# A change to a kernel

A Trainium2 kernel in Tile. Each change is traced through the code before it is run; then its result is given, and at the end why.

## The inputs

From the reference program:

~~~python
D_MODEL = 1024
BATCH = 1
SEQ = 256
DEPTH = 2
HEAD_DIM = 64
H_SB = 4
H_FOX = 4
H_MLA = 4
H_DIL = 4
N_HEADS_OUT = H_SB + H_FOX + H_MLA + H_DIL
D_MIX = N_HEADS_OUT * HEAD_DIM
Q_BLOCK = 128
ROPE_THETA = 10000.0
MLA_Q_LORA = 256
MLA_KV_LORA = 128
MLA_NOPE = 64
MLA_ROPE = 32
MLA_V = HEAD_DIM
DIL_BRANCHES = ((128, 1), (512, 4), (2048, 16))
N_BR = len(DIL_BRANCHES)
N_SB = 3 * H_SB * HEAD_DIM
N_FOX = 3 * H_FOX * HEAD_DIM + H_FOX
N_MLA = MLA_Q_LORA + MLA_KV_LORA + MLA_ROPE
N_DIL = 3 * N_BR * H_DIL * HEAD_DIM
N_IN = N_SB + N_FOX + N_MLA + N_DIL
N_GROUPS = 4
EXPERTS_PER_GROUP = 4
N_EXPERTS = N_GROUPS * EXPERTS_PER_GROUP
TOP_K = 2
D_EXPERT = 512
MOE_BLOCK = 256
LN_EPS = 1e-5
RMS_EPS = 1e-6
D_FF = ((8 * D_MODEL // 3 + 127) // 128) * 128
FFN_HALF = 0.5
N_SUB = 3
ML_HEADS = 4
ML_QK = D_MODEL // 2
ML_V = D_MODEL
ML_DK = ML_QK // ML_HEADS
ML_DV = ML_V // ML_HEADS
ML_CHUNK = 64
ML_IN = 2 * ML_QK + 2 * ML_V + 2 * ML_HEADS
MB_EXPAND = 2
MB_GROUPS = 4
def setup_inputs(seed=0):
    out = dict(first_inputs(seed))
    for name, value in second_inputs(seed + 1).items():
        if name != "x":
            out[name + "_2"] = value
    return out
def setup_inputs(seed=0):
    import zlib
    import numpy as np
    out = dict(_drawn_inputs(seed))
    spreads = {}
    factors = {'b_forget': 3.361,
     'g_cq': 7.152,
     'g_ckv': 5.346,
     'g_head': 4.293,
     'b_group': 8.0,
     'b_expert': 8.0,
     'mb_conv_b_2': 8.0,
     'mb_D_2': 3.714}
    for name, (base, spread) in spreads.items():
        noise = np.random.default_rng([zlib.crc32(name.encode()), seed]).standard_normal(out[name].shape)
        drawn = base * np.exp(spread * noise) if base else spread * noise
        out[name] = __import__('jax').numpy.asarray(drawn.astype(out[name].dtype))
    for name, factor in factors.items():
        out[name] = (out[name] * factor).astype(out[name].dtype)
    return out
~~~

## The kernel

This version passes the check below. Parts that the changes do not touch are left out, as marked.

~~~python
import math
from collections import deque
from contextlib import ExitStack
import numpy as np
import ml_dtypes
import concourse.bass as bass
import concourse.tile as tile
from concourse import mybir
F32 = mybir.dt.float32
F32R = mybir.dt.float32r
BF16 = mybir.dt.bfloat16
I32 = mybir.dt.int32
AF = mybir.ActivationFunctionType
OP = mybir.AluOpType
AX = mybir.AxisListType
PSUM = bass.MemoryType.PSUM
P = 128
NEG = -1e30
D = 1024
KT = 8
DFF = 2816
# ... lines 22 to 27 stand in the diff
LN_EPS = 1e-5
EPS = 1e-6
def _consts():
    i = np.arange(P)
    f, fo = [], {}
    def addf(name, a):
        a = np.asarray(a, np.float32).reshape(P, -1)
        fo[name] = (sum(x.shape[1] for x in f), a.shape[1])
        f.append(a)
# ... lines 37 to 39 left out
    addf("triu1", np.concatenate([triu, np.ones((P, P))], 1))
    addf("ntriu1", -np.concatenate([triu, np.ones((P, P))], 1))
    addf("iota4m", np.broadcast_to(np.arange(4) - 4.0, (P, 4)))
    addf("iota16m", np.broadcast_to(np.arange(16) - 16.0, (P, 16)))
    addf("iota", np.broadcast_to(np.arange(128.0), (P, 128)))
    pos = np.arange(256, dtype=np.float32)
    for name, half in (("dil", 32), ("mla", 16)):
        inv = np.float32(10000.0) ** (-np.arange(half, dtype=np.float32) / np.float32(half))
        ang = pos[:, None] * inv.astype(np.float32)[None, :]
        c, s = np.cos(ang), np.sin(ang)
        cc = np.concatenate([c, c], 1).reshape(2, P, 2 * half).transpose(1, 0, 2)
        ss = np.concatenate([-s, s], 1).reshape(2, P, 2 * half).transpose(1, 0, 2)
# ... lines 52 to 57 left out
    def addb(name, a):
        a = np.asarray(a, np.float32).reshape(P, -1)
        bo[name] = (sum(x.shape[1] for x in b), a.shape[1])
        b.append(a)
# ... lines 62 to 74 left out
class Bank:
    def __init__(self, k, t):
        self.k, self.t, self.started = k, t, False
    def mm(self, out, lhsT, rhs, stop=False):
        self.k.nc.tensor.matmul(out, lhsT, rhs, start=not self.started, stop=stop)
        self.started = True
    def add(self, out, lhsT, rhs):
        self.k.nc.tensor.matmul(out, lhsT, rhs, start=False, stop=True, skip_group_check=True)
    def mm3(self, out, l, r, stop=False):
        self.mm(out, l[0], r[0])
        self.mm(out, l[1], r[0])
        self.mm(out, l[0], r[1], stop)
class K:
    def __init__(self, ctx, tc, A):
        self.tc, self.nc, self.A = tc, tc.nc, A
# ... lines 90 to 92 left out
        self.cp = pool("cp", bufs=1)
        self.sm = pool("sm", bufs=8)
        self.up = pool("up", bufs=1)
        self.free = {UNIT: deque("u%d" % i for i in range(N_UNIT)), HALF: deque("h%d" % i for i in range(N_HALF))}
        self.held = {}
# ... lines 98 to 103 left out
        self.X = [None, None]
# ... lines 105 to 110 left out
        self.F = lambda n: cf[:, _FO[n][0]:_FO[n][0] + _FO[n][1]]
        self.B = lambda n: cb[:, _BO[n][0]:_BO[n][0] + _BO[n][1]]
        self.ones, self.negones = self.F("triu1")[:, P:], self.F("ntriu1")[:, P:]
# ... lines 114 to 118 left out
    def take(self, shape, name, dt=F32):
        n = math.prod(shape)
        size = HALF if n <= HALF else UNIT
        tag = self.free[size].popleft()
        v = self.up.tile([P, size], dt, name=name, tag=tag)[:, :n]
        if len(shape) == 2:
            v = v.rearrange("p (a b) -> p a b", a=shape[0])
        elif len(shape) == 3:
            v = v.rearrange("p (a b c) -> p a b c", a=shape[0], b=shape[1])
        self.held[id(v)] = (v, size, tag)
        return v
    def give(self, *vs):
        for v in vs:
            if isinstance(v, (list, tuple)):
                self.give(*v)
            elif id(v) in self.held:
                _, size, tag = self.held.pop(id(v))
                self.free[size].append(tag)
    def mm(self, out, lhsT, rhs, start=True, stop=True):
        self.nc.tensor.matmul(out, lhsT, rhs, start=start, stop=stop)
    def tr(self, out, in_):
        n = in_.shape[0]
        self.nc.tensor.transpose(out, in_, self.ident[:n, :n])
    def bank(self, pool, tag, name="ps"):
        return pool.tile([P, 512], F32, name=name, tag=tag)
    def ps_mm(self):
        return self.bank(self.pmm, "mm")
    def ps_tr(self):
        return self.bank(self.ptr, "tr")
    def ps_acc(self):
        return self.bank(self.pacc, "acc")
# ... lines 150 to 153 left out
    def small(self, n, dt=F32, tag=None, bufs=8):
        return self.sm.tile([P, n], dt, name="sm%d" % n, tag=tag or "sm%d" % n, bufs=bufs)
    def copy(self, out, in_, eng=None):
        if eng is None:
            self.evq ^= 1
            eng = "v" if self.evq else "s"
        (self.nc.vector.tensor_copy if eng == "v" else self.nc.scalar.copy)(out, in_)
    def rstd(self, ss, scale, eps, n=1):
# ... lines 162 to 176 left out
    def load_w(self, src, kt, n):
        h0 = min(kt, 1024 // n)
        while kt % h0:
            h0 -= 1
        src = src.rearrange("(k p) n -> p k n", p=P)
        def piece(k0):
            w = self.take([h0, n], "w")
            self.nc.sync.dma_start(w, src[:, k0:k0 + h0])
            return w
        return [(k0, h0, lambda k0=k0: piece(k0)) for k0 in range(0, kt, h0)]
    def split(self, k0, h, load, scale=None):
# ... lines 188 to 209 left out
    def xk(self, xT, k, t=None):
        s = slice(0, 256) if t is None else slice(t * P, (t + 1) * P)
        return [x[k // 4][:, k % 4, s] for x in xT]
    def rows_t(self, sp, xT, out, t, first=True, last=True):
        kt = sp[-1][0] + sp[-1][1]
        for k0, h, hi, lo in sp:
            for k in range(h):
                self.mm3(out, self.xk(xT, k0 + k, t), (hi[:, k], lo[:, k]), first and k0 + k == 0, last and k0 + k == kt - 1)
    def dense_rows(self, w, xT, outs):
        kt = w[-1][0] + w[-1][1]
        for k0, h, hi, lo in self.pieces(w):
# ... lines 221 to 223 left out
    def acc_t(self, sp, xT, acc, t, first=True, last=True):
        kb, ke = sp[0][0], sp[-1][0] + sp[-1][1]
        for k0, h, hi, lo in sp:
            for k in range(h):
                for n in range(2):
                    ns = slice(n * 512, (n + 1) * 512)
                    self.mm3(acc[t][n], self.xk(xT, k0 + k, t), (hi[:, k, ns], lo[:, k, ns]), first and k0 + k == kb, last and k0 + k == ke - 1)
    def dense_cols(self, w, blocks, xT):
        kt = w[-1][0] + w[-1][1]
        last = {id(b): i for i, (b, *_) in enumerate(blocks)}
        for k0, h, hi, lo in self.pieces(w):
# ... lines 235 to 237 left out
    def new_xT(self, kt=KT):
        return [[self.take([4, 256], n, F32R) for _ in range(0, kt, 4)] for n in ("xTh", "xTl")]
    def make_xT(self, rows, t, xT, kt=KT, r=None, k0=0, mod=None, bank=None):
        nc = self.nc
        d = self.ident if r is None else self.diag(r)
        for g in range(0, kt, 4):
# ... lines 244 to 253 left out
            if mod is not None:
                src = self.take([4, P], "xTm")
                for j in range(m):
# ... lines 257 to 259 left out
                    else:
                        nc.scalar.activation(src[:, j], ps[:, j], AF.Identity, bias=b, scale=a)
                ps = src[:, :m]
            nc.scalar.copy(h, ps)
            nc.vector.tensor_sub(l, ps, h.bitcast(F32))
            if mod is not None:
                self.give(src)
    def load_params(self):
        nc, A, cp = self.nc, self.A, self.cp
# ... lines 269 to 288 left out
        cols = cp.tile([P, 128 + 96 + 144], F32, name="cols")
        ps = self.ps_tr()
        self.tr(ps[:, :128], r1)
        self.tr(ps[:, 128:224], r2[:96])
        nc.vector.tensor_scalar(cols[:, :48], ps[:, :48], D ** 0.5, None, OP.mult)
        nc.vector.tensor_copy(cols[:, 48:224], ps[:, 48:224])
        ps = self.ps_tr()
        for l in range(2):
            r = self.take([P], "r3")
            nc.sync.dma_start(r[:72], A["ada_b_2"][l].rearrange("(k p) -> k p", p=P))
            self.tr(ps[:, l * 72:(l + 1) * 72], r[:72])
            self.give(r)
        nc.vector.tensor_copy(cols[:, 224:368], ps[:, :144])
        self.cv["ada_b"] = (224, 144)
# ... lines 303 to 309 stand in the diff
            ("b_forget", 8, A["b_forget"].rearrange("l h -> (l h)")),
            ("b_gate", 8, A["ml_b_gate_2"].rearrange("l h -> (l h)")),
# ... lines 312 to 333 stand in the diff
    def rowv(self, name, i=0, n=None):
        o, m = self.rv[name]
        return self.rows[:, o + i:o + i + (n or m - i)]
    def bcast(self, ap):
        b = self.take([D], "bc")
        self.nc.sync.dma_start(b, ap.unsqueeze(0).to_broadcast([P, D]))
        return b
    def log1p_exp(self, pairs):
# ... lines 342 to 344 left out
        with self.tc.issue_after(i.ins):
            for o, _ in pairs:
                i = act(o, o, AF.Exp, scale=-1.0)
        with self.tc.issue_after(i.ins):
            for o, _ in pairs:
                act(o, o, AF.Ln, bias=1.0)
    def mixing(self, l, xT, done):
        nc, A = self.nc, self.A
        V = nc.vector
        win = A["w_in"][l]
        ts = [slice(0, P), slice(P, 256)]
        take, give = self.take, self.give
# ... lines 357 to 369 left out
        def evac_z(dst, ps, scale):
            for s in range(2):
                nc.scalar.mul(dst[64 * s:64 * s + 64, s::2, :], ps[64 * s:64 * s + 64], scale)
# ... lines 373 to 386 left out
        def softmax_pv(ss, vs, t, hs, hb, po, pov):
# ... lines 388 to 395 left out
            for i, s in enumerate(ss):
# ... lines 397 to 400 left out
                pt = self.ps_tr()
# ... lines 402 to 411 left out
        def attend(scores, vs, h0, n=1):
# ... lines 413 to 445 left out
        def mla_low():
# ... lines 447 to 457 left out
        def mla_norm():
            if self.cols is None:
                self.load_params()
            for t in range(2):
# ... lines 462 to 470 left out
                pt = self.ps_tr().rearrange("p (j q) -> p j q", j=4)
# ... lines 472 to 476 left out
        def sb_qk():
# ... lines 478 to 494 left out
        def sb_v_fox_q():
# ... lines 496 to 499 left out
        def fox_kv():
# ... lines 501 to 503 left out
        def sb_attention():
            sqT, skT, lf = self.sqT, self.skT, self.lf
            k0, k1 = [Bank(self, self.ps_acc()) for _ in range(2)], Bank(self, self.ps_acc())
# ... lines 507 to 534 left out
            ws = []
# ... lines 536 to 549 left out
        def mla_up():
            self.qmT, self.kmT, self.vm = z4("qmT"), z4("kmT"), vrows()
            for t in range(2):
# ... lines 553 to 566 left out
                for src, dst, sc in ((q, self.qmT, 96.0 ** -0.5), (k, self.kmT, None)):
                    pt = self.ps_tr().rearrange("p (j q) -> p j q", j=4)
# ... lines 569 to 584 left out
        def fox_attention():
            def scores(bks, ss, t, hs, hb):
                nk = P * (t + 1)
                bk, s = bks[0], ss[0]
# ... lines 589 to 600 left out
        def dil_qk(c):
# ... lines 602 to 608 left out
            for t in range(2):
                r = t2("dr")
                rope(r.rearrange("p (h d) -> p h d", h=8), ps[t].rearrange("p (h d) -> p h d", h=8), t, 8, 32, "dil")
                pt = self.ps_tr().rearrange("p (j q) -> p j q", j=4)
# ... lines 613 to 621 left out
        def dil_v(c):
            if c == 0:
                self.dv = [vrows() for _ in range(3)]
            n = 256 if c else 512
            w = self.load_w(win[:, 3492 + 512 * c:3492 + 512 * c + n], KT, n)
            ps = [self.ps_mm()[:, :n] for _ in range(2)]
            self.dense_rows(w, xT, ps)
            for t in range(2):
                for i in range(n // 256):
                    nc.scalar.copy(self.dv[2 * c + i][:, t, :, :64], heads(ps[t][:, i * 256:(i + 1) * 256]))
        def dil_attention():
            def scores(bks, ss, t, hs, hb):
                nk = P * (t + 1)
                for i in range(3):
                    for j in range(hb):
                        bks[i].mm(ss[i][:, j], self.dq[i][:, hs + j, ts[t]], self.dk[i][:, (hs + j) // 2, :nk])
                    msk = self.B("dil")[:, i * 256 + 256 - nk:i * 256 + 256]
                    bks[i].mm(ss[i], self.identb, msk[:, None, :].to_broadcast([P, hb, nk]), True)
            yield from attend(scores, self.dv, 12, 3)
            give(self.dq, self.dk, self.dv)
            yield
        def project(h0):
            sp = self.splits(self.load_w(A["w_out"][l][64 * h0:64 * h0 + 256], 2, D), self.col("g_head", 8 * l + h0 // 2, 2))
            for t in range(2):
                for n in range(2):
                    p = self.ps_mm()
                    for k, _, hi, lo in sp:
                        ns = slice(n * 512, (n + 1) * 512)
                        self.mm3(p, self.xk(oT, h0 // 2 + k, t), (hi[:, 0, ns], lo[:, 0, ns]), k == 0, k == 1)
                    x = self.X[t][:, n * 512:(n + 1) * 512]
                    if t in added:
                        V.tensor_add(x, x, p)
                    else:
                        V.scalar_tensor_tensor(x, x, ALPHA, p, OP.mult, OP.add)
# ... lines 656 to 659 left out
                    done(t)
                if t == 0:
                    yield
            if added[1] == 4:
                give(oT)
            yield
# ... lines 666 to 672 stand in the diff
            elif c in dense:
                dense[c]()
            elif c in "012":
                dil_qk(int(c))
            elif c in "34":
# ... lines 678 to 680 left out
    def mixed(self, w, xT, rv, bv, outs_v, c0, bc, outs_c):
        kt = w[-1][0] + w[-1][1]
        for k0, h, hi, lo in self.pieces(w):
            for k in range(h):
                kk = k0 + k
                for b in range(2):
                    c = c0 + b * P
# ... lines 688 to 697 stand in the diff
        for n in range(2):
            nc.vector.bn_stats(st[:, 6 * n:6 * n + 6], s[:, n * 512:(n + 1) * 512])
# ... lines 700 to 836 stand in the diff
            return h
        def down(p, h):
            pt = self.ps_tr()
            for j in range(4):
                self.tr(pt[:, j * P:(j + 1) * P], h[:, j * P:(j + 1) * P])
# ... lines 842 to 851 stand in the diff
                give(w)
            give(hT)
            for n in range(2):
# ... lines 855 to 904 stand in the diff
                    V.tensor_mul(tm2, oh, pos[:, t])
                    V.tensor_reduce(pe, tm2, AX.X, OP.add)
                    V.tensor_sub(pe, pe, b1)
                    V.tensor_mul(tm2, oh, G[:, t])
                    V.tensor_reduce(ge, tm2, AX.X, OP.add)
                    Dt, dg = t_(P, "Dt%d" % t), t_(P, "dg%d" % t)
                    V.tensor_scalar(Dt, self.F("iota"), pe, None, OP.is_equal)
                    V.tensor_scalar(dg, Dt, ge, None, OP.mult)
                    Ds.append(Dt)
# ... lines 914 to 925 stand in the diff
                    for k0, hh, load in w:
                        wt = load()
                        for k in range(hh):
                            self.mm(ps, xo[:, k0 + k], wt[:, k], k0 + k == 0, k0 + k == KT - 1)
                        self.give(wt)
                    hp.append(ps)
                self.give(xo)
                h = self.take([512], "ho")
                nc.scalar.activation(h, hp[0], AF.Silu)
                V.tensor_mul(h, h, hp[1])
                pt = self.ps_tr()
                for j in range(4):
                    self.tr(pt[:, j * P:(j + 1) * P], h[:, j * P:(j + 1) * P])
                self.give(h)
# ... lines 940 to 962 stand in the diff
                key, it = self.ada_its[0]
                self.tc.cur_priority += LATE
                next(it)
                self.tc.cur_priority -= LATE
                if key in self.mods:
# ... lines 968 to 970 left out
    def ada_steps(self, key):
        nc, A = self.nc, self.A
        i, s = divmod(key, 3)
        ca = self.cact
        cols = self.cp.tile([P, 24], F32, name="modc", tag="modc%d" % key)
        def sums(c, acc):
            ps = self.ps_tr()
            for j in range(4):
                self.mm(ps[:, j:j + 1], acc[:, j * P:(j + 1) * P], self.ones[:, 0:1])
            self.give(acc)
# ... lines 981 to 985 left out
            elif c >= 4:
                nc.vector.tensor_scalar(o, o, (1.0 if s == 1 else 0.5) * D ** 0.5, None, OP.mult)
        prev = None
        for c in range(7):
            if prev is not None:
                sums(c - 1, prev)
            if c < 6:
                c0 = s * 3 * D + c * 512
                src = A["ada_w_2"][i][:, c0:c0 + 512].rearrange("(k p) n -> p k n", p=P)
                prev = self.take([512], "adac")
                for k0 in range(0, KT, 2):
                    wt = self.take([2, 512], "adaw")
                    nc.sync.dma_start(wt, src[:, k0:k0 + 2])
                    for k in range(2):
                        cc = ca[:, k0 + k:k0 + k + 1]
                        if k0 + k == 0:
                            nc.vector.tensor_scalar(prev, wt[:, k], cc, None, OP.mult)
                        else:
                            nc.vector.scalar_tensor_tensor(prev, wt[:, k], cc, prev, OP.mult, OP.add)
# ... lines 1005 to 1022 left out
        ss = self.small(2, tag="ss2")
# ... lines 1024 to 1030 left out
        self.make_xT(self.X[t], t, xT, r=r, mod=(mod[:, :8], mod[:, 8:16]), bank=self.ps_tr if t else self.ps_mm)
# ... lines 1032 to 1045 left out
    def ffn(self, xT, i, j, done):
        nc, A = self.nc, self.A
        w1, w3, w2 = A["ffn_w1_2"][i, j], A["ffn_w3_2"][i, j], A["ffn_w2_2"][i, j]
        acc = self.new_acc()
# ... lines 1050 to 1077 left out
        def up(c):
            n = chunks[c][1]
            ps = [self.ps_mm()[:, :n] for _ in range(2)]
            self.dense_rows(W1(c), xT, ps)
            g = [silu(p, n) for p in ps]
            ps = [self.ps_mm()[:, :n] for _ in range(2)]
            self.dense_rows(W3(c), xT, ps)
            gT = new_gT()
            for t in range(2):
                gate(g[t], ps[t], n, t, gT)
            return gT
        def down(c, gT):
            for sp in self.pieces(W2(c)):
                for t in range(2):
                    self.acc_t([sp], gT, acc, t, c == 0 and sp[0] == 0, False)
            self.give(gT)
# ... lines 1094 to 1113 left out
    def mlstm(self, xT, done):
        nc, A = self.nc, self.A
        V = nc.vector
        win = A["ml_w_in_2"][0]
        ts = [slice(0, P), slice(P, 256)]
        take, give = self.take, self.give
        T = lambda shape, name: self.sm.tile([P] + shape, F32, name=name, tag=name, bufs=1)
# ... lines 1121 to 1131 left out
        ps = [self.ps_mm()[:, :8] for _ in range(2)]
# ... lines 1133 to 1162 left out
        nc.scalar.activation(EM, EM, AF.Exp, scale=-1.0)
# ... lines 1164 to 1183 left out
        for h in range(4):
            bk = Bank(self, self.ps_acc())
# ... lines 1186 to 1213 left out
        hT = self.new_xT()
        sp = [self.splits(self.load_w(win[:, 2048 + c * 512:2560 + c * 512], KT, 512)) for c in range(2)]
        for t in range(2):
            for c in range(2):
                p = self.ps_mm()
                self.rows_t(sp[c], xT, p, t)
                og = take([512], "og")
# ... lines 1221 to 1227 left out
        acc = self.new_acc()
# ... lines 1229 to 1234 left out
    def mamba(self, xT, done):
        nc, A = self.nc, self.A
        V = nc.vector
        win = A["mb_w_in_2"][0]
        ts = [slice(0, P), slice(P, 256)]
        take, give = self.take, self.give
        T = lambda shape, name, bufs=1: self.sm.tile([P] + shape, F32, name=name, tag=name, bufs=bufs)
# ... lines 1242 to 1253 left out
        ps = [self.ps_mm()[:, :32] for _ in range(2)]
# ... lines 1255 to 1290 left out
        BT, CT = take([4, 256], "BT"), take([4, 256], "CT")
# ... lines 1292 to 1296 left out
        pt = self.ps_tr().rearrange("p (g n) -> p g n", g=4)
# ... lines 1298 to 1300 left out
        for t in range(2):
            pt = self.ps_tr().rearrange("p (g n) -> p g n", g=4)
# ... lines 1303 to 1306 left out
        def x_rows(g):
# ... lines 1308 to 1310 left out
            for t in range(2):
                pt = self.ps_tr()
# ... lines 1313 to 1374 left out
        for g in range(4):
            nxt = x_rows(g + 1) if g < 3 else None
            ys = scan(g, xr)
            if g:
                zs.append(z_rows(g))
            gate(g, ys, zs[g])
            xr = nxt
        give(CT, Br, CB, xT)
        acc = self.new_acc()
        w = self.load_w(A["mb_w_out_2"][0], 2 * KT, D)
        for sp in self.pieces(w[:KT], self.col("mb_norm")):
            for t in range(2):
                self.acc_t([sp], yT, acc, t, sp[0] == 0, False)
        sp = self.splits(w[KT:], self.col("mb_norm"))
        for t in range(2):
            self.acc_t(sp, yT, acc, t, False, True)
            if t:
                give(sp, yT)
            done(t, acc)
    def store_x(self, out):
        for t in range(2):
            self.nc.sync.dma_start(out[0, t * P:(t + 1) * P], self.X[t])
def emit(tc, A, out, upto=99, start=0):
    with ExitStack() as ctx:
# ... lines 1399 to 1402 left out
        def next_xT(n, t):
# ... lines 1404 to 1407 left out
            if n < 4:
                k.make_xT(k.X[t], t, box["xT"])
# ... lines 1410 to 1412 left out
        for m in host:
            if m < start:
                k.modulate([i for i in host[m] if i + 4 >= start])
                k.tick(99)
        for n in range(start, min(10, upto)):
            k.modulate(host.get(n, []))
            if n == start:
# ... lines 1420 to 1429 stand in the diff
            elif n < 4:
                k.moe(n // 2, lambda t, n=n: next_xT(n + 1, t))
            else:
                i, s = divmod(n - 4, 3)
                def sub_done(t, acc, n=n):
                    k.sub_post(acc, t)
                    next_xT(n + 1, t)
                    if n == 9:
                        nc = tc.nc
                        nc.sync.dma_start(out[0, t * P:(t + 1) * P], k.X[t])
# ... lines 1440 to 1445 left out
            k.tick(99)
        if min(10, upto) < 10:
            k.store_x(out)
_INS = ['x', 'w_in', 'b_forget', 'g_cq', 'g_ckv', 'w_uq', 'w_ukv', 'g_head', 'w_out', 'ln1_g', 'ln1_b', 'w_group',
        'b_group', 'w_expert', 'b_expert', 'w1', 'w3', 'w2', 'ln2_g', 'ln2_b', 'c_2', 'ada_w_2', 'ada_b_2',
# ... lines 1451 to 1453 left out
def kernel(**inputs):
# ... lines 1455 to 1457 left out
    arrays, A = {}, {}
    host = {n: np.ascontiguousarray(inputs[n]) for n in _INS}
    host["const_f"], host["const_b"] = _CF, _CB
    for name, a in host.items():
        arrays["in_%s_dram" % name] = a
        A[name] = nc.dram_tensor("in_%s_dram" % name, a.shape, mybir.dt.from_np(a.dtype), kind="ExternalInput").ap()
# ... lines 1464 to 1468 left out
~~~

## The check

Each version is built for the chip and then run in the instruction-level simulator with its race detector on. The run must end, and the outputs must be finite and agree with the reference within bounds. A version can fail by a data race, a semaphore race, a deadlock, NaN or inf, wrong values, a read of memory that it has not written, or a refusal by the build. The simulator fills memory that was never written with NaN and refuses most reads of bytes that still belong to an earlier tile. Tile gives a tile its slot at its first write; tiles of one tag take their slots in the order in which the code first writes them, while other ready work may be reordered; a deadlock over slots is found when the kernel is built.

## Change 1, to the kernel above

~~~diff
--- before.py
+++ after.py
@@ -22,6 +22,8 @@
 ALPHA = (2.0 * 2) ** 0.25
 UNIT, HALF = 1028, 520
 LATE = 100
+KEEP = 14
+OVER_AT = 5
 XORDER = [6, 7, 0, 1, 2, 3, 4, 5]
 MIXORDER = "0l1n234DqDtvDdtukdtSStsFsxtFtFMfMfmMm"
 N_UNIT, N_HALF = 36, 16
@@ -303,7 +305,7 @@
         self.cols = cols
         self.cact = cp.tile([P, 8], F32, name="cact")
         nc.scalar.activation(self.cact, self.col("c"), AF.Silu)
-        row = self.take([112], "row")
+        row = self.take([152], "row")
         o = 0
         self.rv = {}
         for name, n, ap in (
@@ -312,22 +314,24 @@
             ("dt_bias", 32, A["mb_dt_bias_2"].rearrange("l h -> (l h)")),
             ("A_log", 32, A["mb_A_log_2"].rearrange("l h -> (l h)")),
             ("mb_D", 32, A["mb_D_2"].rearrange("l h -> (l h)")),
+            ("route0", 4, A["b_group"][0]),
+            ("", 16, A["b_expert"][0]),
+            ("route1", 4, A["b_group"][1]),
+            ("", 16, A["b_expert"][1]),
         ):
             nc.sync.dma_start(row[0:1, o:o + n], ap.unsqueeze(0))
             self.rv[name] = (o, n)
             o += n
-        rows = cp.tile([P, 112], F32, name="rowsb")
+        rows = cp.tile([P, 152], F32, name="rowsb")
         nc.gpsimd.partition_broadcast(rows, row[0:1])
         self.rows = rows
         self.give(r1, r2, row)
         self.router = []
         for l in range(2):
             wr = cp.tile([P, KT, 20], F32, name="wr%d" % l)
-            br = cp.tile([20, 1], F32, name="br%d" % l)
             for a, b, n in ((0, 4, "group"), (4, 20, "expert")):
                 nc.sync.dma_start(wr[:, :, a:b], A["w_" + n][l].rearrange("(k p) n -> p k n", p=P))
-                nc.sync.dma_start(br[a:b], A["b_" + n][l].unsqueeze(1))
-            self.router.append((wr, br))
+            self.router.append(wr)
     def col(self, name, i=0, n=None):
         o, m = self.cv[name]
         return self.cols[:, o + i:o + i + (n or m - i)]
@@ -666,7 +670,8 @@
         added = {}
         steps = {"S": sb_attention(), "M": mla_attention(), "F": fox_attention(), "D": dil_attention(),
                  "s": project(0), "f": project(4), "m": project(8), "d": project(12)}
-        dense = {"l": mla_low, "q": sb_qk, "v": sb_v_fox_q, "k": fox_kv, "n": mla_norm, "u": mla_up, "t": self.tick}
+        dense = {"l": mla_low, "q": sb_qk, "v": sb_v_fox_q, "k": fox_kv, "n": mla_norm, "u": mla_up, "t": self.tick,
+                 "w": lambda: self.prefetch(KEEP)}
         for c in MIXORDER:
             if c in steps:
                 next(steps[c])
@@ -688,10 +693,6 @@
                     bc.mm3(outs_c[b], (hi[:, k, c:c + P], lo[:, k, c:c + P]), self.xk(xT, kk), kk == kt - 1 and b == 1)
                 for t in range(2):
                     bv.mm3(outs_v[t], self.xk(xT, kk, t), (hi[:, k, rv[0]:rv[1]], lo[:, k, rv[0]:rv[1]]), kk == kt - 1 and t == 1)
-    def residual(self, acc, t, out):
-        for n in range(2):
-            ns = slice(n * 512, (n + 1) * 512)
-            self.nc.vector.scalar_tensor_tensor(out[:, ns], self.X[t][:, ns], ALPHA, acc[t][n], OP.mult, OP.add)
     def layernorm(self, s, g, b):
         nc = self.nc
         st = self.small(12, tag="bns")
@@ -700,137 +701,133 @@
         mv = self.small(2, tag="bna")
         nc.vector.bn_aggr(mv, st)
         r = self.rstd(mv[:, 1:2], 1.0, LN_EPS)
-        nc.vector.scalar_tensor_tensor(s, s, mv[:, 0:1], g, OP.subtract, OP.mult)
-        nc.vector.scalar_tensor_tensor(s, s, r, b, OP.mult, OP.add)
+        for n in range(2):
+            ns = slice(n * 512, (n + 1) * 512)
+            nc.vector.scalar_tensor_tensor(s[:, ns], s[:, ns], mv[:, 0:1], g[:, ns], OP.subtract, OP.mult)
+        for n in range(2):
+            ns = slice(n * 512, (n + 1) * 512)
+            nc.vector.scalar_tensor_tensor(s[:, ns], s[:, ns], r, b[:, ns], OP.mult, OP.add)
+    def experts(self, l):
+        A = self.A
+        for p in range(8):
+            for name, kt, n in (("w1", KT, 512), ("w3", KT, 512), ("w2", 4, D)):
+                for pair in zip(*(self.load_w(A[name][l, 2 * p + c], kt, n) for c in range(2))):
+                    for _, _, load in pair:
+                        yield load()
+    def prefetch(self, keep):
+        while len(self.free[UNIT]) > keep:
+            self.ahead.append(next(self.stream))
+    def weight(self):
+        return self.ahead.popleft() if self.ahead else next(self.stream)
+    def route(self, l, t):
+        nc = self.nc
+        V = nc.vector
+        take, give = self.take, self.give
+        if t == 0:
+            T = lambda shape, name, dt=F32: self.sm.tile([P] + shape, dt, name=name, tag=name, bufs=1)
+            self.G, self.pos, self.Ab, self.Ds = T([2, 16], "G"), T([2, 16], "pos"), T([2, 16], "Ab", BF16), []
+        G, pos, Ab = self.G, self.pos, self.Ab
+        xT = [take([4, P], "xTf") for g in range(2)]
+        for g in range(2):
+            ps = self.ps_tr().rearrange("p (j q) -> p j q", j=4)
+            for j in range(4):
+                self.tr(ps[:, j], self.X[t][:, (4 * g + j) * P:(4 * g + j + 1) * P])
+            self.copy(xT[g], ps, "vs"[g])
+        pl = self.ps_tr()[:, :20]
+        for k in range(KT):
+            self.mm(pl, xT[k // 4][:, k % 4], self.router[l][:, k], k == 0, k == KT - 1)
+        give(xT)
+        sm = lambda n, name: self.small(n, tag="rt" + name, bufs=2)
+        L = sm(20, "L")
+        V.tensor_tensor(L, pl, self.rowv("route%d" % l, 0, 20), OP.add)
+        four = lambda a: a.rearrange("p (g e) -> p g e", e=4)
+        wide = lambda a: a[:, :, None].to_broadcast([P, a.shape[1], 4])
+        i4 = self.F("iota4m")[:, None, :]
+        def first_max(v, n, name):
+            m, oh, i = sm(n, name + "m"), sm(4 * n, name + "h"), sm(n, name + "i")
+            V.tensor_reduce(m, four(v), AX.X, OP.max)
+            V.tensor_tensor(four(oh), four(v), wide(m), OP.is_equal)
+            V.tensor_tensor(four(oh), four(oh), i4.to_broadcast([P, n, 4]), OP.mult)
+            V.tensor_reduce(i, four(oh), AX.X, OP.min)
+            V.tensor_tensor(four(oh), wide(i), i4.to_broadcast([P, n, 4]), OP.is_equal)
+            return m, oh
+        m1, oh1 = first_max(L, 5, "a")
+        og, oe1 = wide(oh1[:, 0:4]), oh1[:, 4:20]
+        e = sm(16, "e")
+        V.scalar_tensor_tensor(e, oe1, -3e38, L[:, 4:20], OP.mult, OP.add)
+        m2, oe2 = first_max(e, 4, "b")
+        As = sm(16, "As")
+        V.tensor_add(As, oe1, oe2)
+        V.tensor_tensor(four(As), four(As), og, OP.mult)
+        V.tensor_copy(Ab[:, t], As)
+        pr = self.ps_tr()[:, :16]
+        self.mm(pr, self.B("striu"), Ab[:, t], True, t == 0)
+        if t:
+            self.mm(pr, self.B("ones"), Ab[:, 0], False, True)
+        V.scalar_tensor_tensor(pos[:, t], pr, 1.0, As, OP.add, OP.mult)
+        V.tensor_scalar(pos[:, t], pos[:, t], -1.0, None, OP.add)
+        Ds = [take([8, 64], "Ds") for q in range(2)]
+        i64 = self.F("iota")[:, :64][:, None, :].to_broadcast([P, 8, 64])
+        for q in range(2):
+            V.tensor_tensor(Ds[q], i64, pos[:, t, 8 * q:8 * q + 8][:, :, None].to_broadcast([P, 8, 64]), OP.is_equal)
+        self.Ds.append(Ds)
+        ex, gd, sg, den, g1, g2, e2 = sm(4, "ex"), sm(4, "gd"), sm(1, "sg"), sm(4, "dn"), sm(4, "g1"), sm(4, "g2"), sm(16, "e2")
+        V.tensor_sub(ex, m2, m1[:, 1:5])
+        V.tensor_scalar(gd, L[:, 0:4], m1[:, 0:1], None, OP.subtract)
+        nc.scalar.activation(ex, ex, AF.Exp)
+        nc.scalar.activation(gd, gd, AF.Exp)
+        V.tensor_reduce(sg, gd, AX.X, OP.add)
+        V.tensor_scalar(den, ex, 1.0, sg, OP.add, OP.mult)
+        V.reciprocal(g1, den)
+        V.tensor_mul(g2, ex, g1)
+        V.tensor_tensor(four(e2), four(oe2), wide(g2), OP.mult)
+        V.tensor_tensor(four(oe1), four(oe1), wide(g1), OP.mult)
+        V.tensor_add(e2, e2, oe1)
+        V.tensor_tensor(G[:, t].rearrange("p (g e) -> p g e", e=4), four(e2), og, OP.mult)
     def moe(self, l, done):
         nc, A, tc = self.nc, self.A, self.tc
         V = nc.vector
-        ts = [slice(0, P), slice(P, 256)]
         take, give = self.take, self.give
         T = lambda shape, name, dt=F32: self.sm.tile([P] + shape, dt, name=name, tag=name, bufs=1)
-        G, pos, cnt, Ab = T([2, 16], "G"), T([2, 16], "pos"), T([16], "cnt"), T([2, 16], "Ab", BF16)
-        nj = self.sm.tile([1, 1], I32, name="nj", tag="nj", bufs=1)
-        wr, br = self.router[l]
-        xh, xl, Ds = [], [], []
-        i4 = self.F("iota4m")
-        i64 = self.F("iota")[:, :64][:, None, :].to_broadcast([P, 16, 64])
-        for t in range(2):
-            xT = take([KT, P], "xTf")
-            for g in range(2):
-                ps = self.ps_tr().rearrange("p (j q) -> p j q", j=4)
-                for j in range(4):
-                    self.tr(ps[:, j], self.X[t][:, (4 * g + j) * P:(4 * g + j + 1) * P])
-                self.copy(xT[:, 4 * g:4 * g + 4], ps)
-            pl = self.ps_mm()[:20, :P]
-            for k in range(KT):
-                self.mm(pl, wr[:, k], xT[:, k], k == 0, k == KT - 1)
-            lT_ = take([P], "lT")
-            lT = lT_[:20]
-            nc.scalar.activation(lT, pl, AF.Identity, bias=br)
-            pt = self.ps_tr()[:, :20]
-            self.tr(pt, lT)
-            give(xT, lT_)
-            L = self.small(20, tag="L", bufs=2)
-            V.tensor_copy(L, pt)
-            sm = lambda n, name: self.small(n, tag="rt" + name, bufs=2)
-            def first_max(v, name):
-                m, oh, i = sm(1, name + "m"), sm(4, name + "h"), sm(1, name + "i")
-                V.tensor_reduce(m, v, AX.X, OP.max)
-                V.scalar_tensor_tensor(oh, v, m, i4, OP.is_equal, OP.mult)
-                V.tensor_reduce(i, oh, AX.X, OP.min)
-                V.tensor_scalar(oh, i4, i, None, OP.is_equal)
-                return m, oh
-            gl, el = L[:, 0:4], L[:, 4:20].rearrange("p (g e) -> p g e", g=4)
-            gm, ohg = first_max(gl, "g")
-            sel = sm(16, "sel").rearrange("p (g e) -> p g e", g=4)
-            og = ohg[:, :, None].to_broadcast([P, 4, 4])
-            V.tensor_tensor(sel, el, og, OP.mult)
-            e4 = sm(4, "e4")
-            V.tensor_reduce(e4, sel.rearrange("p g e -> p e g"), AX.X, OP.add)
-            m1, oh1 = first_max(e4, "a")
-            V.scalar_tensor_tensor(e4, oh1, -3e38, e4, OP.mult, OP.add)
-            m2, oh2 = first_max(e4, "b")
-            a4 = sm(4, "a4")
-            V.tensor_add(a4, oh1, oh2)
-            As = sm(16, "As")
-            V.tensor_tensor(As.rearrange("p (g e) -> p g e", g=4), og, a4[:, None, :].to_broadcast([P, 4, 4]), OP.mult)
-            V.tensor_copy(Ab[:, t], As)
-            pr = self.ps_tr()[:, :16]
-            self.mm(pr, self.B("striu"), Ab[:, t], True, t == 0)
-            if t:
-                self.mm(pr, self.B("ones"), Ab[:, 0], False, True)
-            V.scalar_tensor_tensor(pos[:, t], pr, 1.0, As, OP.add, OP.mult)
-            V.tensor_scalar(pos[:, t], pos[:, t], -1.0, None, OP.add)
-            Ds.append(take([16, 64], "Ds", F32R))
-            V.tensor_tensor(Ds[t], i64, pos[:, t][:, :, None].to_broadcast([P, 16, 64]), OP.is_equal)
-            xh.append(take([D], "xh", F32R))
-            xl.append(take([D], "xl", F32R))
-            nc.scalar.copy(xh[t], self.X[t])
-            V.tensor_sub(xl[t], self.X[t], xh[t].bitcast(F32))
-            ex, gd, sg, den, g1, g2, e2 = sm(1, "ex"), sm(4, "gd"), sm(1, "sg"), sm(1, "dn"), sm(1, "g1"), sm(1, "g2"), sm(4, "e2")
-            V.tensor_sub(ex, m2, m1)
-            nc.scalar.activation(ex, ex, AF.Exp)
-            V.tensor_scalar(gd, gl, gm, None, OP.subtract)
-            nc.scalar.activation(gd, gd, AF.Exp)
-            V.tensor_reduce(sg, gd, AX.X, OP.add)
-            V.scalar_tensor_tensor(den, ex, 1.0, sg, OP.add, OP.mult)
-            V.reciprocal(g1, den)
-            V.tensor_mul(g2, ex, g1)
-            V.tensor_scalar(e2, oh2, g2, None, OP.mult)
-            V.scalar_tensor_tensor(e2, oh1, g1, e2, OP.mult, OP.add)
-            V.tensor_tensor(G[:, t].rearrange("p (g e) -> p g e", g=4), og, e2[:, None, :].to_broadcast([P, 4, 4]), OP.mult)
-        xe = []
-        for q in range(2):
-            ab = [[take([4, 256], "xe") for _ in range(2)] for _ in range(2)]
-            for k in range(KT):
-                ps = self.ps_mm()
-                n = 0
-                for t in range(2):
-                    for x in (xh, xl):
-                        self.mm(ps, x[t][:, k * P:(k + 1) * P], Ds[t][:, 8 * q:8 * q + 8].rearrange("p e s -> p (e s)"), n == 0, n == 3)
-                        n += 1
-                for h in range(2):
-                    self.copy(ab[h][k // 4][:, k % 4], ps[:, h * 256:(h + 1) * 256])
-            xe += ab
-        give(xh, xl)
-        CT = [take([8, P], "CT") for _ in range(2)]
-        for t in range(2):
-            for q in range(2):
+        G, pos, Ab, Ds = self.G, self.pos, self.Ab, self.Ds
+        CT = [[None, None], [None, None]]
+        def dispatch(q):
+            xe = [take([4, 256], "xe") for _ in range(2)]
+            for k in range(0, KT, 2):
+                bk = Bank(self, self.ps_mm())
+                for j in range(2):
+                    for t in range(2):
+                        bk.mm(bk.t[:, j * 256:(j + 1) * 256], self.X[t][:, (k + j) * P:(k + j + 1) * P],
+                              Ds[t][q // 2][:, q % 2 * 4:q % 2 * 4 + 4].rearrange("p e s -> p (e s)"), j == 1 and t == 1)
+                self.copy(xe[k // 4][:, k % 4:k % 4 + 2], bk.t.rearrange("p (j s) -> p j s", j=2))
+            return xe
+        def collect(q):
+            for t in range(2):
                 dg = take([8, 64], "dg")
-                V.tensor_tensor(dg, Ds[t][:, 8 * q:8 * q + 8].bitcast(F32), G[:, t, 8 * q:8 * q + 8][:, :, None].to_broadcast([P, 8, 64]), OP.mult)
+                V.tensor_tensor(dg, Ds[t][q], G[:, t, 8 * q:8 * q + 8][:, :, None].to_broadcast([P, 8, 64]), OP.mult)
+                give(Ds[t][q])
                 dgf = dg.rearrange("p e s -> p (e s)")
                 ps = self.ps_tr().rearrange("p (j q) -> p j q", j=4)
                 for j in range(4):
                     self.tr(ps[:, j], dgf[:, j * P:(j + 1) * P])
-                self.copy(CT[t][:, 4 * q:4 * q + 4], ps)
+                CT[t][q] = take([4, P], "CT")
+                self.copy(CT[t][q], ps)
                 give(dg)
-        give(Ds)
-        pr = self.ps_tr()[:, :16]
-        self.mm(pr, self.B("ones"), Ab[:, 0], True, False)
-        self.mm(pr, self.B("ones"), Ab[:, 1], False, True)
-        V.tensor_copy(cnt, pr)
-        f1, f2, n1 = self.small(16, tag="f16", bufs=2), self.small(16, tag="f16", bufs=2), self.small(1, tag="n1", bufs=2)
-        V.tensor_scalar(f1, cnt, 64.5, None, OP.is_gt)
-        V.scalar_tensor_tensor(f2, cnt, 192.5, f1, OP.is_gt, OP.add)
-        V.tensor_reduce(n1, f2, AX.X, OP.add)
-        V.tensor_copy(nj, n1[0:1])
         acc = [[self.ps_acc() for _ in range(2)] for _ in range(2)]
-        def up(p):
+        def up(p, xe):
             hp = []
-            for name in ("w1", "w3"):
-                ws = [self.load_w(A[name][l, 2 * p + c], KT, 512) for c in range(2)]
+            for _ in range(2):
                 ps = self.ps_mm()
-                for pair in zip(*ws):
-                    w = [load() for _, _, load in pair]
-                    for kk in range(pair[0][1]):
-                        k = pair[0][0] + kk
+                for k0 in range(0, KT, 2):
+                    w = [self.weight() for _ in range(2)]
+                    for k in (k0, k0 + 1):
                         for c in range(2):
                             s0 = (p % 2) * P + 64 * c
-                            self.mm(ps[64 * c:64 * c + 64], xe[p // 2][k // 4][:, k % 4, s0:s0 + 64], w[c][:, kk], k == 0, k == KT - 1)
+                            self.mm(ps[64 * c:64 * c + 64], xe[k // 4][:, k % 4, s0:s0 + 64], w[c][:, k - k0], k == 0, k == KT - 1)
                     give(w)
                 hp.append(ps)
             if p % 2:
-                give(xe[p // 2])
+                give(xe)
             h = take([512], "h")
             nc.scalar.activation(h, hp[0], AF.Silu)
             V.tensor_mul(h, h, hp[1])
@@ -842,10 +839,9 @@
             give(h)
             hT = take([4, P], "hT")
             V.tensor_copy(hT, pt.rearrange("p (j q) -> p j q", j=4))
-            ws = [self.load_w(A["w2"][l, 2 * p + c], 4, D) for c in range(2)]
             py = [self.ps_mm() for _ in range(2)]
-            for k, pair in enumerate(zip(*ws)):
-                w = [load() for _, _, load in pair]
+            for k in range(4):
+                w = [self.weight() for _ in range(2)]
                 for n in range(2):
                     for c in range(2):
                         self.mm(py[n][64 * c:64 * c + 64], hT[:, k, 64 * c:64 * c + 64], w[c][:, 0, n * 512:(n + 1) * 512], k == 0, k == 3)
@@ -855,50 +851,77 @@
                 y = take([512], "y")
                 self.copy(y, py[n])
                 for t in range(2):
-                    self.mm(acc[t][n], CT[t][:, p], y, p == 0, p == 7)
+                    self.mm(acc[t][n], CT[t][p // 4][:, p % 4], y, p == 0, p == 7)
                 give(y)
         for p in range(8):
-            down(p, up(p))
+            if p % 2 == 0:
+                xe = dispatch(p // 2)
+            h = up(p, xe)
+            if p == 0:
+                cnt, nj = T([16], "cnt"), self.sm.tile([1, 1], I32, name="nj", tag="nj", bufs=1)
+                pr = self.ps_tr()[:, :16]
+                self.mm(pr, self.B("ones"), Ab[:, 0], True, False)
+                self.mm(pr, self.B("ones"), Ab[:, 1], False, True)
+                V.tensor_copy(cnt, pr)
+                f1, f2, n1 = self.small(16, tag="f16", bufs=2), self.small(16, tag="f16", bufs=2), self.small(1, tag="n1", bufs=2)
+                V.tensor_scalar(f1, cnt, 64.5, None, OP.is_gt)
+                V.scalar_tensor_tensor(f2, cnt, 192.5, f1, OP.is_gt, OP.add)
+                V.tensor_reduce(n1, f2, AX.X, OP.add)
+                V.tensor_copy(nj, n1[0:1])
+                first = self.first_over(cnt)
+            if p % 4 == 0:
+                collect(p // 4)
+            down(p, h)
+            if p == OVER_AT:
+                ss = [take([D], "x") for t in range(2)]
+                for t in range(2):
+                    nc.scalar.mul(ss[t], self.X[t], ALPHA)
+                v = nc.values_load(nj, min_val=0, max_val=9)
+                e = nc.values_load(first[0], engines=[mybir.EngineType.SP], min_val=0, max_val=15)
+                with tc.If(v > 0):
+                    self.overflow(l, v, G, pos, cnt, first, e, ss)
         give(CT)
-        ss = [take([D], "x") for t in range(2)]
-        for t in range(2):
-            self.residual(acc, t, ss[t])
-        v = nc.values_load(nj, min_val=0, max_val=9)
-        with tc.If(v > 0):
-            self.overflow(l, v, G, pos, cnt, ss)
         gb = [self.bcast(A[n][l]) for n in ("ln2_g", "ln2_b")]
         for t in range(2):
+            for n in range(2):
+                s = ss[t][:, n * 512:(n + 1) * 512]
+                V.tensor_add(s, s, acc[t][n])
             self.layernorm(ss[t], *gb)
             give(self.X[t])
             self.X[t] = ss[t]
             if t:
                 give(gb)
             done(t)
-    def overflow(self, l, njobs, G, pos, cnt, ss):
+    def first_over(self, cnt, base=None):
+        V = self.nc.vector
+        oh, i1 = self.small(16, tag="ovoh", bufs=1), self.small(1, tag="ovi", bufs=1)
+        ei = self.sm.tile([1, 1], I32, name="ei", tag="ei", bufs=1)
+        i16 = self.F("iota16m")
+        if base is None:
+            V.scalar_tensor_tensor(oh, cnt, 64.5, i16, OP.is_gt, OP.mult)
+        else:
+            V.tensor_tensor(oh, cnt, base, OP.is_gt)
+            V.tensor_mul(oh, oh, i16)
+        V.tensor_reduce(i1, oh, AX.X, OP.min)
+        V.tensor_scalar(oh, i16, i1, None, OP.is_equal)
+        V.tensor_scalar(ei, i1[0:1], 16.0, 15.0, OP.add, OP.min)
+        return ei, oh
+    def overflow(self, l, njobs, G, pos, cnt, first, e, ss):
         nc, A, tc = self.nc, self.A, self.tc
         V = nc.vector
         ts = [slice(0, P), slice(P, 256)]
         with tc.tile_pool(name="ov%d" % l, bufs=1) as op:
-            t_ = lambda n, name, dt=F32: op.tile([P, n], dt, name=name)
+            t_ = lambda n, name, dt=F32: op.tile([P, n], dt, name=name, tag=name)
             base = t_(16, "base")
             V.memset(base, 64.0)
-            def job():
-                oh, i1 = t_(16, "oh"), t_(1, "i1")
-                i16 = self.F("iota16m")
-                V.tensor_tensor(oh, cnt, base, OP.is_gt)
-                V.tensor_mul(oh, oh, i16)
-                V.tensor_reduce(i1, oh, AX.X, OP.min)
-                V.tensor_scalar(oh, i16, i1, None, OP.is_equal)
-                ei = op.tile([1, 1], I32, name="ei")
-                V.tensor_scalar(ei, i1[0:1], 16.0, None, OP.add)
-                e = nc.values_load(ei, engines=[mybir.EngineType.SP], min_val=0, max_val=15)
+            def job(e, oh):
                 w1 = self.load_w(A["w1"][l, bass.ds(e, 1)].rearrange("a k n -> (a k) n"), KT, 512)
                 w3 = self.load_w(A["w3"][l, bass.ds(e, 1)].rearrange("a k n -> (a k) n"), KT, 512)
                 b1, tm = t_(1, "b1"), t_(16, "tm")
                 V.tensor_mul(tm, oh, base)
                 V.tensor_reduce(b1, tm, AX.X, OP.add)
                 V.scalar_tensor_tensor(base, oh, 128.0, base, OP.mult, OP.add)
-                cT = op.tile([P, 256], F32, name="cT")
+                cT = t_(256, "cT")
                 Ds = []
                 for t in range(2):
                     pe, ge, tm2 = t_(1, "pe%d" % t), t_(1, "ge%d" % t), t_(16, "tm2%d" % t)
@@ -914,12 +937,16 @@
                     pt = self.ps_tr()[:, :P]
                     self.tr(pt, dg)
                     V.tensor_copy(cT[:, ts[t]], pt)
+                    self.give(dg)
                 xo = self.take([KT, P], "xo")
-                for k in range(KT):
-                    ps = self.ps_tr()[:, :P]
-                    for t in range(2):
-                        self.mm(ps, self.X[t][:, k * P:(k + 1) * P], Ds[t], t == 0, t == 1)
-                    self.copy(xo[:, k], ps)
+                for g in range(2):
+                    bk = Bank(self, self.ps_tr())
+                    for j in range(4):
+                        k = 4 * g + j
+                        for t in range(2):
+                            bk.mm(bk.t[:, j * P:(j + 1) * P], self.X[t][:, k * P:(k + 1) * P], Ds[t], j == 3 and t == 1)
+                    self.copy(xo[:, 4 * g:4 * g + 4], bk.t.rearrange("p (j q) -> p j q", j=4))
+                self.give(Ds)
                 hp = []
                 for w in (w1, w3):
                     ps = self.ps_mm()
@@ -940,23 +967,27 @@
                 hT = self.take([4, P], "hTo")
                 V.tensor_copy(hT, pt.rearrange("p (j q) -> p j q", j=4))
                 w2 = self.load_w(A["w2"][l, bass.ds(e, 1)].rearrange("a k n -> (a k) n"), 4, D)
-                y = self.take([D], "yo")
-                w2 = [load() for _, _, load in w2]
+                y = [self.take([512], "yo") for _ in range(2)]
+                ps = [self.ps_mm() for _ in range(2)]
+                for k in range(4):
+                    wt = w2[k][2]()
+                    for n in range(2):
+                        self.mm(ps[n], hT[:, k], wt[:, 0, n * 512:(n + 1) * 512], k == 0, k == 3)
+                    self.give(wt)
                 for n in range(2):
-                    ns = slice(n * 512, (n + 1) * 512)
-                    ps = self.ps_mm()
-                    for k in range(4):
-                        self.mm(ps, hT[:, k], w2[k][:, 0, ns], k == 0, k == 3)
-                    self.copy(y[:, ns], ps)
+                    self.copy(y[n], ps[n])
+                for n in range(2):
                     for t in range(2):
-                        pa = self.ps_acc()
-                        self.mm(pa, cT[:, ts[t]], y[:, ns])
-                        V.tensor_add(ss[t][:, ns], ss[t][:, ns], pa)
-                self.give(y, hT, w2)
-            job()
+                        p = self.ps_mm()
+                        self.mm(p, cT[:, ts[t]], y[n])
+                        s = ss[t][:, n * 512:(n + 1) * 512]
+                        V.tensor_add(s, s, p)
+                self.give(y, hT, cT)
+            job(e, first[1])
             with tc.If(njobs > 1):
                 with tc.For_i(1, njobs, 1):
-                    job()
+                    ei, oh = self.first_over(cnt, base)
+                    job(nc.values_load(ei, engines=[mybir.EngineType.SP], min_val=0, max_val=15), oh)
     def tick(self, n=1):
         for _ in range(n):
             if self.ada_its:
@@ -1420,10 +1451,12 @@
                 for t in range(2):
                     next_xT(n, t)
             if n in (0, 2):
+                k.stream, k.ahead = k.experts(n // 2), deque()
                 def mix_done(t, n=n):
                     if t == 0:
                         box["gb"] = [k.bcast(A[v][n // 2]) for v in ("ln1_g", "ln1_b")]
                     k.layernorm(k.X[t], *box["gb"])
+                    k.route(n // 2, t)
                     if t:
                         k.give(box["gb"])
                 k.mixing(n // 2, box["xT"], mix_done)
~~~

### Trace

1. Hunks in order.
 - Constants `KEEP = 14`, `OVER_AT = 5`. `N_UNIT, N_HALF = 36, 16` is unchanged.
 - `load_params`: `row` and `rowsb` grow from 112 to 152 columns; the `br` tiles go.
 - `mixing`: `dense` gains a "w" entry; `MIXORDER` is unchanged.
 - `residual` is removed; `layernorm` works in two halves of 512.
 - New `experts`, `prefetch`, `weight` and `route`. `route` takes `Ds` as two HALF tiles per t.
 - `moe`: `dispatch(q)` per four experts, `collect(q)` per eight, weights from the stream, the overflow block moved after p = 5.
 - `overflow`: explicit tags, `first_over`, `Bank` for `xo`, `ps_mm` instead of `ps_acc`.
 - `emit`: makes the stream and calls `k.route` in `mix_done`.

2. Do the parameter rows fit? 8 + 8 + 32 + 32 + 32 = 112, plus 4 + 16 + 4 + 16 gives 152. `rowv("route%d" % l, 0, 20)` spans the 4 group and 16 expert biases, which are adjacent. 152 is at most 520, so `row` is a HALF tile. `load_params` runs from `mla_norm` ("n" in `MIXORDER`), before any `done`. This closes.

3. Does the weight stream come in the order of its readers? `load_w` with n = 512 gives h0 = 2, so four pieces; zipped over c this yields c0, c1 for k0 = 0, 2, 4, 6. `up` calls `self.weight()` twice per k0 for w1, then w3. For w2, h0 = 1 and four pairs match `for k in range(4)` in `down`. No "w" stands in `MIXORDER`, so `ahead` is empty and every weight is taken at use. The order agrees.

4. Is the routing arithmetic the same? `pl` is [128, 20] from `xT` as lhsT and `router[l][:, k]` as rhs, with one PSUM input to the add. `first_max(L, 5, "a")` treats columns 0:4 as group 0 of five, and `m1[:, 1:5]`, `m2` and `ex` are all [P, 4]. `den` is (ex + 1) * sg with `sg` as a [P, 1] scalar. `og` views `oh1[:, 0:4]`, while the in-place product writes only `oh1[:, 4:20]`. Nothing wrong here.

5. Does `dispatch` accumulate properly in its shared bank? `Bank.mm` sends start only at j = 0, t = 0. By the Trainium skill's page on PSUM, that clears the bits of the whole 2 KiB bank; j = 1, t = 0 then overwrites columns 256:512 and t = 1 adds. All 128 partitions are written. `Ds[t][q // 2][:, q % 2 * 4:...]` names experts 4q to 4q + 3, and `up` reads `s0 = (p % 2) * P + 64 * c`. The indices match.

6. How long does each `Ds` tile live? `dispatch(q)` reads `Ds[t][q // 2]`: q = 0 at p = 0 and q = 1 at p = 2 read `Ds[t][0]`; q = 2 at p = 4 and q = 3 at p = 6 read `Ds[t][1]`. But `if p % 4 == 0: collect(p // 4)` runs at p = 0 and p = 4 and does `give(Ds[t][q])`. So each tag goes back to the free list two trips before its last read. Does another tile take that tag before the read?

7. First half. `self.free[size]` is FIFO (`popleft`, `append`). At the start of `moe` the `Ds` tiles hold 4 of 16 HALF tags, so 12 are free if nothing else holds one (a pending `adac` would be another; call the extra holders x).
 - p = 0: `h` 1, `dg` and `CT` for t = 0 make 3, for t = 1 make 5; then `hT`, `y`, `y` make 8. The given tags stand behind the original 12.
 - p = 1: `h`, `hT`, `y`, `y` make 12.
 - p = 2: `dispatch(1)` is written before the next HALF take. With x = 0 this half escapes by exactly zero spare tags; with x = 1 the second `y` of p = 1 takes the tag of `Ds[0][0]`.

8. Second half. At p = 4 the held HALF tiles are `CT[0][0]`, `CT[1][0]`, `Ds[0][1]`, `Ds[1][1]`: again 12 free. p = 4 makes 8 takes and p = 5 makes 4, so all 12 are used once and the front of the list is the tag of `Ds[0][1]`. Now `if p == OVER_AT` is reached. `ss` is [D], which is UNIT. Inside `overflow`, `xo` and `w` are UNIT, and `Dt`, `dg`, `cT` come from pool `op`. The next HALF take is `h = self.take([512], "ho")`, which pops the tag of `Ds[0][1]`. `hTo` then pops the `dg` tag, the first `yo` the tag of `Ds[1][1]`. With x > 0 the tag is reached even sooner. So the take falls before `dispatch(3)` on every count.

9. What follows from that? `self.up` has `bufs=1`, so `ho` gets its slot at its first write, `nc.scalar.activation(h, hp[0], AF.Silu)`, only once `Ds[0][1]` is released, and that release waits for all its accessors. The last ones are the `dispatch(3)` matmuls at p = 6 (and none of them is conditional). Can `dispatch(3)` run first? It writes tag "mm" through `Bank(self, self.ps_mm())`, and tiles of a tag are first written in code order. The `hp`, `ps` and `p` tiles of `overflow` use that tag earlier in the code, and the later ones need `ho` through `hT`. The block is also an `If`, scheduled as a unit, so its inside cannot be interleaved with p = 6. The chain is: `ho` waits for the release of `Ds[0][1]`, that for `dispatch(3)`, that for the overflow's "mm" tiles, those for `ho`. This is a cycle, and it stands whether or not the branch is taken at run time, since the code is traced regardless.

10. Could it show as stale data instead? The second tile is not written over the live one, since the slot allocator holds the write back. The cycle therefore meets the scheduler first.

11. Remaining places. `give(dg)`, `give(Ds)` and `give(cT)` in `overflow` find ids not in `held`, so they do nothing. The open `acc` banks are not needed by `overflow`, which now uses `ps_mm`. `first_over` clamps to 15 when no expert is over. The final add of `acc` onto the scaled `ss` replaces `residual`. No second fault appears.

12. Weighing: the early `give(Ds[t][q])` is the one fault. In the first half it may escape by the tag count; in the second the tag is taken on any count, ahead of `dispatch(3)`, with x = 0 by the overflow block at p = 5. The forecast is a slot deadlock found when the kernel is built.

Verdict before the run: it deadlocks (chance of passing: 7 in 100).

### Result

The version deadlocked.

~~~text
DeadlockException: Deadlock detected!
Tile w_3910 (needed by I-3911, InstDMACopy from kernel.py::186) is waiting for a slot of tag 'u1' of pool 'up' (bufs=1); all of that tag's slots are held by x_78.
Tile bc_7596 (needed by I-7597, InstDMACopy from kernel.py::343) is waiting for a slot of tag 'u17' of pool 'up' (bufs=1); all of that tag's slots are held by x_3106.
Tile w_7628 (needed by I-7629, InstDMACopy from kernel.py::186) is waiting for a slot of tag 'u18' of pool 'up' (bufs=1); all of that tag's slots are held by x_3107.
Tile w_3611 (needed by I-3612, InstDMACopy from kernel.py::186) is waiting for a slot of tag 'u35' of pool 'up' (bufs=1); all of that tag's slots are held by w_3469.
Tile w_3613 (needed by I-3614, InstDMACopy from kernel.py::186) is waiting for a slot of tag 'u14' of pool 'up' (bufs=1); all of that tag's slots are held by w_3471.
Tile ho_3231 (needed by I-3134, BassTileConditionalBlock from kernel.py::881) is waiting for a slot of tag 'h0' of pool 'up' (bufs=1); all of that tag's slots are held by Ds_2090.
Tile w_3620 (needed by I-3621, InstDMACopy from kernel.py::186) is waiting for a slot of tag 'u25' of pool 'up' (bufs=1); all of that tag's slots are held by w_3477.
Tile w_3622 (needed by I-3623, InstDMACopy from kernel.py::186) is waiting for a slot of tag 'u21' of pool 'up' (bufs=1); all of that tag's slots are held by w_3479.
If the tiles on a line above must be live at the same time, raise bufs= for their tag or give some of them another tag.
  line 1498, in kernel: with tile.TileContext(nc, schedule_with_timeline_sim=True) as tc:
~~~

## Trying a fix

Step 6 names the fault and step 9 the cycle. In the message, `ho_3231`, needed by the conditional block I-3134, waits for tag 'h0', held by `Ds_2090`. `give(Ds[t][q])` in `collect` must move behind the odd `dispatch`, its last reader.

~~~diff
--- before.py
+++ after.py
@@ -806,5 +806,4 @@
                 dg = take([8, 64], "dg")
                 V.tensor_tensor(dg, Ds[t][q], G[:, t, 8 * q:8 * q + 8][:, :, None].to_broadcast([P, 8, 64]), OP.mult)
-                give(Ds[t][q])
                 dgf = dg.rearrange("p e s -> p (e s)")
                 ps = self.ps_tr().rearrange("p (j q) -> p j q", j=4)
@@ -857,4 +856,6 @@
             if p % 2 == 0:
                 xe = dispatch(p // 2)
+                if p % 4 == 2:
+                    give([Ds[t][p // 4] for t in range(2)])
             h = up(p, xe)
             if p == 0:
~~~

Each `Ds` pair now returns its tags at p = 2 or p = 6, after `collect` and both `dispatch` calls that read it, so `ho` cannot draw a live tag. The HALF peak in `moe` is 8 at p = 0 (4 `Ds`, `h`, 2 `CT`, `dg`) and 8 at p = 4, plus any pending `adac`, against 16. The remaining risk is a second fault hidden behind this one, in the moved overflow block or in the routing values. Chance of passing: 84 in 100.

The patched version deadlocked.

~~~text
DeadlockException: Deadlock detected!
Tile sm16_3288 (needed by I-3275, BassTileConditionalBlock from kernel.py::988) is waiting for a slot of tag 'ovoh' of pool 'sm' (bufs=1); all of that tag's slots are held by sm16_2372.
If the tiles on a line above must be live at the same time, raise bufs= for their tag or give some of them another tag.
  line 1499, in kernel: with tile.TileContext(nc, schedule_with_timeline_sim=True) as tc:
~~~

### A second try, on top of the first

The first fault is gone: no `Ds` or 'h' tag is named, and a fault that it hid now shows. `sm16_3288`, needed by conditional block I-3275, waits for tag 'ovoh' (bufs=1), held by `sm16_2372`. The latter is `oh` of `first_over(cnt)` at p = 0; the former is `oh` of `first_over(cnt, base)` inside `tc.If(njobs > 1)`. `job(e, first[1])` still reads the outer `oh` inside the outer `If`. That block counts as one unit outside, so this release likely follows the whole block, while the nested block within it needs the slot. The line of the change with `tag="ovoh", bufs=1` sets this off. A repair can supply a second slot. The `ovi` and `ei` tiles have their last reads before the outer `If`, so one slot each serves.

~~~diff
--- before.py
+++ after.py
@@ -896,5 +896,5 @@
     def first_over(self, cnt, base=None):
         V = self.nc.vector
-        oh, i1 = self.small(16, tag="ovoh", bufs=1), self.small(1, tag="ovi", bufs=1)
+        oh, i1 = self.small(16, tag="ovoh", bufs=2), self.small(1, tag="ovi", bufs=1)
         ei = self.sm.tile([1, 1], I32, name="ei", tag="ei", bufs=1)
         i16 = self.F("iota16m")
~~~

With two slots the loop's `oh` is written beside the outer one, and the outer one may stay held until the outer block ends. Only these two are live together in a layer, and both are free before the next layer's first. The cost is 64 bytes per partition before padding. The risk left is a wait for `ovi` or `ei` that the message did not print, or a fault met only when the simulator runs; both look smaller than the fault cured. Chance of passing: 83 in 100.

The patched version passed the check.

The run passes with both patches, so the `give` moved in the first try and the second `ovoh` slot cure the two deadlocks for the check; the patched version was not run on a chip. No run tested the `ovoh` hunk alone. The first forecast's peak of 8 leaves out `overflow`, where 2 `Ds`, 4 `CT`, `hTo` and 2 `yo` make 9 of 16. Given up: two HALF tags stay held two trips longer per `Ds` pair.

## Why change 1 failed

Two rules decide the case. The first comes from the code's FIFO tags with `bufs=1` and Tile's slot order: a tag may go back ahead of its last reader only if no tile that draws it in between has to be written before that reader can run. Here `ho` drew it inside the block, and `dispatch(3)` could not run before the block. Before the change, `give(Ds)` stood after every matmul that read `Ds` and ahead of the block, so the block could not draw a live tag.

The second rule is borne out by the second and third runs: a tile made outside a conditional block and still read inside it keeps its slot while the block is scheduled as a unit, so a nested block cannot wait for that slot. It needs another slot or another tag. Before the change, `oh` was made inside `job`, within the block, and its reads in the first `job()` ended before `tc.If(njobs > 1)`. `first_over` moved the first `oh` outside the block while the loop kept its tag.

On a chip. The build stops while the instructions are being ordered, so no program exists and nothing reaches a chip.

The trace in hindsight. Step 8 decided the first fault: its 8 + 4 = 12 takes, recounted, lead `ho` to the tag of `Ds[0][1]`. Step 9 is inexact in naming `nc.scalar.activation(h, hp[0], AF.Silu)` as the point where `ho` needs its slot: the message puts the need at the conditional block as a whole. The cycle stands. The zero holders of step 7 rested on left-out lines; `ho` as the waiter fits x = 0. Step 11's "No second fault appears" and step 12's "the one fault" are false: `ovoh` with `bufs=1` is read in the block through `first[1]` and written again in its loop. The patched version gives that tag two slots.

To carry over. When a tile's tag is returned by hand to a FIFO list with `bufs=1`, check whether every reader stands before the return in code order. If one does not, count the takes up to that reader: a tile that draws the tag in between must not be one that the reader has to wait for, through data, through slot order or because it lies in a conditional block that comes first. When a tile made outside a conditional block is read inside it, check that no tile written inside it, in a nested block as here or elsewhere in it, has to wait for the same slot.
